# A change to a kernel

A Trainium2 kernel in raw Bass. Each change is traced through the code before it is run; then its result is given, and at the end why.

## The inputs

From the reference program:

~~~python
D_MODEL = 1024
BATCH = 1
SEQ = 256
DEPTH = 2
CTX_LEN = 256
GRID_W = 64
EPS = 1e-6
BR_WIDTH = D_MODEL // 2
N_BRANCH = 3
DA_SUB = 64
DA_VDIM = 2 * DA_SUB
DA_HEADS = BR_WIDTH // DA_VDIM
DA_QK = DA_HEADS * 2 * DA_SUB
BLOCK_Q = 128
ROPE_BASE = 10000.0
ROPE_NF = DA_SUB // 4
HY_WIDTH = BR_WIDTH
HY_SHORT = 3
HY_BANDS = 16
HY_EMB = 1 + 2 * HY_BANDS
HY_HIDDEN = 64
HY_TARGET = 1e-2
HY_FAST_DECAY = 0.3
HY_SLOW_DECAY = 1.5
HY_MIN_DECAY = math.log(HY_TARGET) / HY_SLOW_DECAY
HY_MAX_DECAY = math.log(HY_TARGET) / HY_FAST_DECAY
GM_WIDTH = BR_WIDTH
GM_GROUPS = 8
GM_CHUNK = 128
COL_K = 0
COL_V = COL_K + DA_QK
COL_Q = COL_V + BR_WIDTH
COL_GA = COL_Q + DA_QK
COL_HY = COL_GA + BR_WIDTH
COL_GB = COL_HY + 3 * HY_WIDTH
COL_GM = COL_GB + BR_WIDTH
COL_GC = COL_GM + 2 * GM_WIDTH
COL_MG = COL_GC + BR_WIDTH
COL_END = COL_MG + N_BRANCH * D_MODEL
N_HEADS = 16
HEAD_DIM = 64
ATTN_DIM = N_HEADS * HEAD_DIM
ROT_DIM = HEAD_DIM // 4
ROPE_THETA = 500000.0
D_FF = 2816
def setup_inputs(seed=0):
    out = dict(first_inputs(seed))
    for name, value in second_inputs(seed + 1).items():
        if name != "x":
            out[name + "_2"] = value
    return out
def setup_inputs(seed=0):
    import zlib
    import numpy as np
    out = dict(_drawn_inputs(seed))
    spreads = {}
    factors = {'da_lambda': 5.81,
     'da_subln': 4.72,
     'hy_short_b': 3.471,
     'gm_ln_g': 8.0,
     'gm_ln_b': 8.0,
     'gm_bs': 2.708,
     'ffn1_norm_2': 5.003,
     'mix_norm_2': 7.568,
     'ffn2_norm_2': 5.536,
     'kv_norm_2': 8.0,
     'final_norm_2': 2.722}
    for name, (base, spread) in spreads.items():
        noise = np.random.default_rng([zlib.crc32(name.encode()), seed]).standard_normal(out[name].shape)
        drawn = base * np.exp(spread * noise) if base else spread * noise
        out[name] = __import__('jax').numpy.asarray(drawn.astype(out[name].dtype))
    for name, factor in factors.items():
        out[name] = (out[name] * factor).astype(out[name].dtype)
    return out
~~~

## The kernel

This version passes the check below. Parts that the changes do not touch are left out, as marked.

~~~python
import math
from contextlib import ExitStack
import concourse.bass as bass
import numpy as np
from concourse import mybir
F32 = mybir.dt.float32
F32R = mybir.dt.float32r
ALU = mybir.AluOpType
ACT = mybir.ActivationFunctionType
AX_X = mybir.AxisListType.X
P = 128
T = 256
TT = T // P
D = 1024
KD = D // P
BR = 512
KB = BR // P
DEPTH = 2
# ... lines 19 to 23 left out
RING = 3
# ... lines 25 to 36 left out
ADA_SLOTS = 3 * D // P
ADA_TURN = 6
ADA_TURNS = ADA_SLOTS // ADA_TURN
# ... lines 40 to 42 left out
for _l in range(DEPTH):
# ... lines 44 to 60 left out
def build(nc, weights, x_in, ctx_in, cols_in, consts_in, filter_consts_in, layer_in, filter_in, lam_in, out):
# ... lines 62 to 74 left out
    dram_pass = [ADA_SLOTS, 2 * ADA_SLOTS + PASS_SLOTS]
    stretch("ada0", 0, ADA_SLOTS)
    stretch("pass0", dram_pass[0], PASS_SLOTS)
    stretch("pass1", dram_pass[0], MERGE_AT)
    stretch("pass1_merge", None, MERGE_SLOTS + ADA_SLOTS)
# ... lines 80 to 99 left out
    with ctx:
        def sb(name, shape, dt=F32):
            return ctx.enter_context(nc.sbuf_tensor(name, shape, dt))
        def sem(name):
            return ctx.enter_context(nc.semaphore(name))
# ... lines 105 to 109 left out
        cx = sb("cx", [P, KD, T])
# ... lines 111 to 119 left out
        consts = sb("consts", [P, nconsts])
        layer = sb("layer", [P, nlayer])
        spec_re = sb("spec_re", [P, DEPTH, 2, BR])
        spec_im = sb("spec_im", [P, DEPTH, 2, BR])
        spec_ny = sb("spec_ny", [P, DEPTH, BR])
# ... lines 125 to 130 left out
        mod = sb("mod", [P, DEPTH, 24, 2])
        gain = sb("gain", [P, DEPTH, KD, 2])
        gate = sb("gate", [P, DEPTH, KD, 2])
# ... lines 134 to 138 left out
        def const(name):
            a, b = const_at[name]
            return consts[:, a:b]
# ... lines 142 to 179 left out
        fil = scratch(0, DEPTH * nfilter).rearrange("p (l n) -> p l n", l=DEPTH)
        arg = scratch(2304, 512).rearrange("p (l n) -> p l n", l=DEPTH)
        turns = scratch(2816, 512).rearrange("p (l n) -> p l n", l=DEPTH)
        hid1 = scratch(3328, 512).rearrange("p (l n) -> p l n", l=DEPTH)
        hid2 = scratch(3840, 512).rearrange("p (l n) -> p l n", l=DEPTH)
        lam_rows = scratch(4608, 512).rearrange("p (l n) -> p l n", l=DEPTH)
        fconsts = scratch(5120, nfconsts)
# ... lines 187 to 197 left out
            a, b = filter_at[name]
            return fil[0:rows, l, a:b]
        def fconst(name):
            a, b = fconst_at[name]
            return fconsts[:, a:b]
        neg_max = stat[:, 0:8]
        mx = stat[:, 8:16]
        den = stat[:, 16:24]
        rden = stat[:, 24:32]
        head_ss = stat[:, 32:40]
        head_rt = stat[:, 40:48]
        head_rs = stat[:, 48:56]
        ln_sum = stat[:, 64:66]
        ln_ss = stat[:, 66:68]
        ln_rt = stat[:, 68:70]
        ln_rs = stat[:, 70:72]
        dots = stat[:, 72:74]
        dot_exp = stat[:, 74:76]
        lam = stat[:, 76:77]
        wden = stat[:, 80:82]
        signal = stat[:, 82:83]
        by_layer = stat[:, 84:88].rearrange("p (l n) -> p l n", l=DEPTH)
        neg_lam = by_layer[:, :, 0:1]
        subln_g = by_layer[:, :, 1:2]
        raw_loaded = [sem(f"raw_loaded{r}") for r in range(RING)]
        w_hi_ready = sem("w_hi_ready")
        w_lo_ready = sem("w_lo_ready")
        w_used = sem("w_used")
        consts_loaded = sem("consts_loaded")
# ... lines 227 to 232 stand in the diff
        cond_act = sem("cond_act")
        cond_hi = sem("cond_hi")
        cond_ready = sem("cond_ready")
        ada_rows_ready = sem("ada_rows_ready")
        ada_turned = sem("ada_turned")
        ada_taken = sem("ada_taken")
        fil_mm = sem("fil_mm")
        fil_arg = sem("fil_arg")
        fil_sin = sem("fil_sin")
        fil_h = sem("fil_h")
        fil_sq = sem("fil_sq")
        fil_rt = sem("fil_rt")
        fil_taken = sem("fil_taken")
        cols_loaded = sem("cols_loaded")
        lam_dots = sem("lam_dots")
        lam_exp = sem("lam_exp")
        src_ready = sem("src_ready")
        sq_ready = sem("sq_ready")
        ms_ready = sem("ms_ready")
        rt_ready = sem("rt_ready")
        norm_v = sem("norm_v")
        norm_hi = sem("norm_hi")
        norm_lo = sem("norm_lo")
        dve_evac = sem("dve_evac")
        act_evac = sem("act_evac")
        tap_ready = sem("tap_ready")
        rope_in = sem("rope_in")
# ... lines 260 to 308 left out
        def at(value, i, per):
            return value if i is None else i * per + value
# ... lines 311 to 316 left out
        def sources(p):
            return cx if ON_CTX[p] else x
# ... lines 319 to 336 left out
        def _(sp):
            def load(n, d, i=None, per=RING, dper=RING):
                r = n % RING
                if i is not None:
                    src = weights[bass.ds(i * dper + d, 1)].rearrange("o p n -> (o p) n")
                    sp.wait_ge(w_lo_ready, i * per + (n - RING + 1))
                else:
                    src = weights[d]
                    if n >= RING:
                        sp.wait_ge(w_lo_ready, n - RING + 1)
                sp.dma_start(raw[:, r, :], src).then_inc(raw_loaded[r], 16)
            for n0, d0, count in stretches:
                if d0 is None:
                    dm, da = dram_pass[0] + MERGE_AT, dram_pass[1] - ADA_SLOTS
                    with sp.Fori(0, 4) as i:
                        for b in range(3):
                            for j in range(2):
                                load(n0 + 5 * b + j, da + 2 * b + j, i, 15, ADA_TURN)
                            for j in range(3):
                                load(n0 + 5 * b + 2 + j, dm + 3 * b + j, i, 15, 9)
                    continue
                first = RING if n0 == 0 else 0
                for j in range(first):
                    load(n0 + j, d0 + j)
                turns_ = (count - first) // RING
                if turns_ > 1:
                    with sp.Fori(0, turns_) as i:
                        for j in range(RING):
                            load(n0 + first + j, d0 + first + j, i)
                    first += turns_ * RING
                for j in range(first, count):
                    load(n0 + j, d0 + j)
# ... lines 369 to 380 stand in the diff
            pool.dma_start(layer[:, :], layer_in[1]).then_inc(layer_loaded, 16)
            pool.wait_ge(out_ready, KD)
            pool.dma_start(out, normed).then_inc(out_stored, 16)
            pool.wait_ge(out_stored, 16)
        @block.tensor
        def _(pe):
            def mm3(dst, hi, lo, m_hi_, m_lo_, first, last, **kw):
                pe.matmul(dst, hi, m_hi_, start=first, stop=False, **kw)
                pe.matmul(dst, hi, m_lo_, start=False, stop=False, **kw)
                return pe.matmul(dst, lo, m_hi_, start=False, stop=last, **kw)
            def slot_ready(c, i, per):
                pe.wait_ge(w_lo_ready, at(c + 1, i, per))
            def project(c, dst, i=None, per=0, tiles=None, hi=h_hi, lo=h_lo, nk=KD):
                slot_ready(c, i, per)
                r = c % RING
                for kk in range(nk):
                    if tiles is not None:
                        pe.wait_ge(*tiles(kk))
                    w = slice(kk * P, kk * P + P)
                    mm = mm3(dst, w_hi[:, r, w], w_lo[:, r, w], hi[:, kk, :], lo[:, kk, :],
                             kk == 0, kk == nk - 1)
                mm.then_inc(w_used, 1)
            def pair(c, bank, i=None, per=0, tiles=None, hi=h_hi, lo=h_lo):
                project(c, PS[:, bank, 0:T], i, per, tiles, hi, lo)
                project(c + 1, PS[:, bank, T:2 * T], i, per, None, hi, lo)
            def token_pair(c, bank, hi=h_hi, lo=h_lo):
                slot_ready(c, None, 0)
                slot_ready(c + 1, None, 0)
# ... lines 409 to 416 left out
                mm.then_inc(w_used, 2)
            def norm(nid):
                bank = NORM_BANK(nid)
                for c in range(4):
                    pe.wait_ge(sq_ready, 4 * MS_ORDER.index(nid) + c + 1)
                    for kk in (2 * c, 2 * c + 1):
                        mm = pe.matmul(PS[:, bank, 0:T], ones[:, :], squares_of(nid)[:, kk, :], start=(kk == 0),
                                       stop=(kk == KD - 1))
                mm.then_inc(ms_ready, 1)
            def normed_tiles(nid_lo):
                return lambda kk: (norm_lo, KD * nid_lo + kk + 1)
            def ada(c, turn, m, banks, i=None):
                per = 0 if i is None else MERGE_TURN
                if m == 1 and turn > 0:
                    pe.wait_ge(ada_taken, at(turn, i, 1))
                if m == 2:
                    pe.wait_ge(ada_rows_ready, at(3 * turn + 1, i, 3))
                dst = PS[0:4, banks[m % 2], 0:T]
                for half in range(2):
                    slot_ready(c + half, i, per)
                    r = (c + half) % RING
                    for j in range(4):
                        kk, w = 4 * half + j, slice(j * T, (j + 1) * T)
                        pe.matmul(dst, c_parts[:, kk, :], w_hi[:, r, w], start=(kk == 0), stop=False)
                        mm = pe.matmul(dst, c_parts[:, kk, :], w_lo[:, r, w], start=False, stop=(kk == KD - 1))
                    mm.then_inc(w_used, 1)
            def ada_turn(turn, bank, i=None):
                pe.wait_ge(ada_rows_ready, at(3 * turn + 3, i, 3))
                for j in range(6):
                    mm = pe.matmul(PS[:, bank, 2 * j:2 * j + 2], ada_rows[0:4, j * P:(j + 1) * P], col("ada_sum", 0, 2)[0:4, :],
                                   start=True, stop=True)
                mm.then_inc(ada_turned, 1)
# ... lines 449 to 455 stand in the diff
                        lhs, rhs = filt(l, "w1", 33), fconst("filter_z")[0:33, :]
                    else:
                        pe.wait_ge(fil_sin, l + 1)
                        lhs, rhs = filt(l, "w2", 64), hid1[0:64, l, :]
                    pe.matmul(PS[0:64, 4 + 2 * n + l, 0:T], lhs, rhs, start=True, stop=True).then_inc(fil_mm, 1)
            def filter_taps(l):
                pe.wait_ge(fil_sin, DEPTH + l + 1)
                if l == 1:
                    pe.wait_ge(fil_taken, 1)
                for d in range(2):
                    for t in range(TT):
# ... lines 467 to 477 stand in the diff
                dft_n = fconst("dft_nyq").rearrange("p (t f) -> p t f", t=TT)
                for f in range(2):
                    for t in range(TT):
                        pe.matmul(PS[:, 4 + f, :], dft_c[:, t, f * P:(f + 1) * P], h_sum[:, t, :],
                                  start=(t == 0), stop=(t == 1))
                for f in range(2):
                    for t in range(TT):
                        pe.matmul(PS[:, 6 + f, :], dft_s[:, t, f * P:(f + 1) * P], h_dif[:, t, :],
                                  start=(t == 0), stop=(t == 1))
                for t in range(TT):
                    mm = pe.matmul(PS[:, 3, :], dft_n[:, t, :], h_sum[:, t, :], start=(t == 0), stop=(t == 1))
                mm.then_inc(fil_mm, 1)
            def rotate(n, perm):
                pe.wait_ge(rope_in, n + 1)
                if n >= 1:
                    pe.wait_ge(rope_out, n)
                pe.matmul(PS[:, MISC, :], const(perm), rope_raw[:, n % 2, :], start=True,
                          stop=True).then_inc(rope_rot, 1)
            def scores(p, n):
                h, qt = n // 2, n % 2
                if n >= 1:
                    pe.wait_ge(p_ready, 8 * p + n)
                kt = key_tiles(p)
                for m in range(2):
                    s = slice(SUB * m, SUB * m + SUB)
                    for g in range(len(kt) // 2):
                        base = 0 if kt[2 * g] == 0 else 4
# ... lines 505 to 507 left out
            def turn(p, n):
# ... lines 509 to 524 left out
            def keys_queries(p, nid_lo, behind_second=None):
# ... lines 526 to 528 left out
                for j in range(4):
# ... lines 530 to 534 left out
                    if j == 1 and behind_second is not None:
                        norm(behind_second)
# ... lines 537 to 540 left out
            def run_pass(p):
# ... lines 542 to 544 left out
                for n in range(8):
# ... lines 546 to 559 left out
                    turn(p, n)
# ... lines 561 to 615 left out
                with pe.Fori(0, 4) as i:
                    for b in range(3):
# ... lines 618 to 628 left out
                        mm.then_inc(w_used, 1)
                        pair(c + 1, 2 * b + 1, i, per)
                    if p == 1:
                        ada_turn(ADA_TURNS, 7, i)
# ... lines 633 to 644 left out
            def down(c, s, f, i, per, last):
# ... lines 646 to 651 left out
                mm.then_inc(w_used, 1)
            def ffn(n, nid_lo):
# ... lines 654 to 657 left out
                def gate_up(c, s, i, base, tiles=None):
                    pe.wait_ge(gu_free, base if i is None else i * 2 + base)
                    pair(c, 2 * s, i, 12, tiles)
                    pair(c + 2, 2 * s + 1, i, 12)
                def downs(c, s, i, base, last=False):
                    pe.wait_ge(act_ready, base if i is None else i * 2 + base)
# ... lines 664 to 710 left out
                    turn2(n, unit)
                    if unit + 2 < 8:
                        scores2(n, unit + 2)
                    values2(n, unit)
            def projected(c0, n0, npairs, nid_lo):
                for j in range(npairs):
                    if j >= 2:
                        pe.wait_ge(rope_in, n0 + j - 1)
                    pair(c0 + 2 * j, j % 2, tiles=normed_tiles(nid_lo) if j == 0 else None)
                    if j >= 1:
                        rotate(n0 + j - 1, "perm_b")
            def values_projected(c0, n0, taken_):
                for j in range(4):
                    if j < 2:
                        pe.wait_ge(rope_in, n0 + j)
                    else:
                        pe.wait_ge(qkv_evac, taken_ + j - 1)
                    token_pair(c0 + 2 * j, j % 2)
                    if j == 0:
                        rotate(n0, "perm_b")
            def out_proj(n, event, name):
                c0 = start[name]
                for j in range(4):
                    if j >= 2:
                        pe.wait_ge(src_ready, 4 * event + j - 1)
                    pair(c0 + 2 * j, 4 + j % 2, hi=g_hi, lo=g_lo,
                         tiles=(lambda kk: (o2_ready, 8 * n + kk + 1)) if j == 0 else None)
# ... lines 738 to 754 stand in the diff
            branch_sum(0, 0)
            norm(2)
            for j in range(1, 4):
                branch_sum(0, j)
            keys_queries(1, 1, behind_second=1)
            run_pass(1)
            branch_sum(1, 0)
            norm(4)
            for j in range(1, 4):
                branch_sum(1, j)
            ctx_keys(2)
            norm(3)
            ctx_values()
            norm(5)
            keys_queries(2, 3)
            run_pass(2)
            for j in range(4):
                branch_sum(2, j)
            norm(6)
            norm(7)
            ffn(0, 4)
            norm(8)
            projected(start["qkv0"], 8, 8, 5)
            values_projected(start["qkv0"] + 16, 15, 0)
            pe.wait_ge(rope_out, 16)
            pe.wait_ge(qkv_evac, 4)
            attention2(0)
            out_proj(0, 7, "wo0")
            norm(9)
            ffn(1, 6)
            norm(10)
            projected(start["kv"], 16, 4, 7)
            values_projected(start["kv"] + 8, 19, 4)
            norm(11)
            ffn(2, 8)
            norm(12)
            projected(start["q1"], 20, 4, 9)
            rotate(23, "perm_b")
            pe.wait_ge(rope_out, 24)
            attention2(1)
            out_proj(1, 10, "wo1")
            norm(13)
            ffn(3, 10)
            norm(14)
        @block.scalar
        def _(act):
            chain = [0]
            def link(ins):
                chain[0] += 1
                ins.then_inc(act_chain, 1)
                act.wait_ge(act_chain, chain[0])
            def split(c, i=None, per=0):
                if i is None and c >= TOTAL:
                    return
                r = c % RING
                if i is None:
                    act.wait_ge(raw_loaded[r], 16 * (c // RING + 1))
                    if c >= RING:
                        act.wait_ge(w_used, c - RING + 1)
                else:
                    act.wait_ge(raw_loaded[r], i * (16 * per // RING) + 16 * (c // RING + 1))
                    act.wait_ge(w_used, i * per + (c - RING + 1))
                nc.scalar.activation(w_hi[:, r, :], raw[:, r, :], ACT.Copy).then_inc(w_hi_ready, 1)
            def splits(c, n=2):
                for j in range(n):
                    split(c + j + RING)
# ... lines 821 to 827 stand in the diff
                                         ACT.Square).then_inc(sq_ready, 1)
            def root(nid):
                act.wait_ge(ms_ready, MS_ORDER.index(nid) + 1)
                nc.scalar.activation(rt, PS[:, NORM_BANK(nid), 0:T], ACT.Sqrt, bias=eps[:, 0:1]).then_inc(rt_ready, 1)
            def norm(nid, src, event=None):
                squares(nid, src, event)
                root(nid)
            def high(nid_lo, shift=None, hi=h_hi):
                for kk in range(KD):
                    act.wait_ge(norm_v, KD * nid_lo + kk + 1)
                    if shift is None:
                        ins = nc.scalar.activation(hi[:, kk, :], normed_of(nid_lo)[:, kk, :], ACT.Copy)
                    else:
                        ins = nc.scalar.activation(hi[:, kk, :], normed_of(nid_lo)[:, kk, :], ACT.Identity, bias=shift(kk))
                    ins.then_inc(norm_hi, 1)
            def sines(n):
                for l in range(DEPTH):
                    act.wait_ge(fil_arg, DEPTH * n + l + 1)
                    nc.scalar.activation((hid1, hid2)[n][0:64, l, :], arg[0:64, l, :], ACT.Sin).then_inc(fil_sin, 1)
            def tap_squares(l):
                act.wait_ge(fil_h, l + 1)
                nc.scalar.activation(h_sq[:, :, :, :], hw[:, :, :, :], ACT.Square).then_inc(fil_sq, 1)
            def tap_roots(l):
                act.wait_ge(fil_mm, [6, 9][l])
                nc.scalar.activation(conv_rt, PS[:, 2, :], ACT.Sqrt, scale=float(D)).then_inc(fil_rt, 1)
            def lambdas():
                for l in range(DEPTH):
                    act.wait_ge(lam_dots, l + 1)
                    nc.scalar.activation(dot_exp, dots, ACT.Exp).then_inc(lam_exp, 1)
# ... lines 857 to 871 left out
            def taps(p, j):
                l = LAYER_OF[p]
                act.wait_ge(w_used, start[f"pass{p}"] + part["hy"] + 2 * j + 2)
# ... lines 875 to 886 left out
            def keys_queries(p, behind_second=None, src=None, event=None):
                c0 = start[f"pass{p}"]
                splits(c0)
                if behind_second is not None:
                    squares(behind_second, src, event)
                splits(c0 + 2)
                if behind_second is not None:
                    root(behind_second)
                splits(c0 + 4, 4)
                splits(c0 + part["v"])
            def run_pass(p):
# ... lines 898 to 910 left out
                for j in range(2):
                    act.wait_ge(w_used, c0 + part["gu"] + 2 * j + 2)
                    nc.scalar.activation(gu[:, 2 * j:2 * j + 2, :], PS[:, j, :], ACT.Gelu).then_inc(act_evac, 1)
                for j in range(2):
                    act.wait_ge(w_used, c0 + part["gv"] + 2 * j + 2)
# ... lines 916 to 918 left out
                def gates(name, b):
                    for j in range(2):
                        c = c0 + part[name] + 2 * j
                        act.wait_ge(w_used, c + 2)
# ... lines 923 to 937 left out
                with act.Fori(0, 4) as i:
                    for b in range(3):
# ... lines 940 to 943 left out
                        act.wait_ge(w_used, i * per + (c + 3))
# ... lines 945 to 947 left out
                act.wait_ge(w_used, start[f"pass{p}_wo"])
# ... lines 949 to 951 left out
            def ffn(n):
                c0 = start[f"ffn{n}"]
                def post(c, s, i, base, sbase):
                    for j in range(3):
                        split(c + j + RING, i, 12)
                    act.wait_ge(gu_free, base if i is None else i * 2 + base)
                    act.wait_ge(w_used, c + 4 if i is None else i * 12 + (c + 4))
# ... lines 959 to 972 left out
                    post(c, pr % 2, None, g + pr + 1, 0)
                    downs(c + 4, None)
                downs(c0 + FFN_SLOTS - 2, None)
            def exps2(n, unit):
                b = unit % 2
                act.wait_ge(nm2_ready, 8 * n + unit + 1)
                for h in range(2):
                    m = 4 * b + h
                    nc.scalar.activation(probs2[:, b, h, 0:P], biased[:, b, h, 0:P], ACT.Exp,
                                         bias=neg_max[:, m:m + 1], accum_out=den[:, m:m + 1])
                    ins = nc.scalar.activation(probs2[:, b, h, P:SEG], biased[:, b, h, P:SEG], ACT.Exp,
                                               bias=neg_max[:, m + 2:m + 3], accum_out=den[:, m + 2:m + 3])
                ins.then_inc(p2_ready, 1)
            def take_turned2(n, unit):
                act.wait_ge(turned2, 8 * n + unit + 1)
                nc.scalar.activation(probs2_t[:, unit % 2, :, :], PS[:, TURN:TURN + 2, 0:SEG], ACT.Copy).then_inc(p2t_ready, 1)
            def heads_high(n, unit):
                act.wait_ge(pv2_done, 8 * n + unit + 1)
                nc.scalar.activation(g_hi[:, unit, :], PS[:, 6, 0:T], ACT.Copy).then_inc(o2_hi, 1)
            def attention2(n):
                exps2(n, 0)
                for unit in range(8):
                    if unit + 1 < 8:
                        exps2(n, unit + 1)
                    take_turned2(n, unit)
                    heads_high(n, unit)
            act.wait_ge(ones_ready, 1)
            act.wait_ge(cols_loaded, 16)
# ... lines 1001 to 1019 stand in the diff
            splits(start["pass0_wo"])
            root(2)
            splits(start["pass0_wo"] + 2, 6)
            act.wait_ge(w_used, start["pass1"])
            high(1, lambda kk: mod[:, 0, kk, 0:1])
            keys_queries(1, 1, branch_out, OUT_EVENT[0])
            run_pass(1)
            squares(4, cx, 1)
            splits(start["pass1_wo"])
            root(4)
            high(2, lambda kk: mod[:, 1, kk, 1:2], g_hi)
            splits(start["pass1_wo"] + 2, 6)
            squares(3, branch_out, OUT_EVENT[1])
            splits(start["ctx_k"], 4)
            root(3)
            splits(start["ctx_v"], 4)
            norm(5, x, 3)
            high(3, lambda kk: mod[:, 1, kk, 0:1])
            keys_queries(2)
            run_pass(2)
            splits(start["pass2_wo"], 8)
            norm(6, branch_out, OUT_EVENT[2])
            norm(7, x, 5)
            high(4)
            ffn(0)
            norm(8, x, 6)
            high(5)
            splits(start["qkv0"], 24)
            attention2(0)
            splits(start["wo0"], 8)
            norm(9, x, 7)
            high(6)
            ffn(1)
            norm(10, x, 8)
            high(7)
            splits(start["kv"], 16)
            norm(11, x, 8)
            high(8)
            ffn(2)
            norm(12, x, 9)
# ... lines 1060 to 1063 left out
            norm(13, x, 10)
            high(10)
            ffn(3)
            norm(14, x, 11)
        @block.vector
        def _(dve):
# ... lines 1070 to 1075 left out
            def split(c, i=None, per=0):
                if i is None and c >= TOTAL:
                    return
                r = c % RING
                dve.wait_ge(w_hi_ready, c + 1 if i is None else i * per + (c + 1))
                V.tensor_tensor(w_lo[:, r, :], raw[:, r, :], f32(w_hi[:, r, :]), ALU.subtract).then_inc(w_lo_ready, 1)
            def splits(c, n=2):
                for j in range(n):
                    split(c + j + RING)
# ... lines 1085 to 1087 left out
            def norm_split(nid, nid_lo, src, g, shift=None, hi=h_hi, lo=h_lo):
                norm_rstd(nid)
                def scale_(kk):
                    V.scalar_tensor_tensor(normed_of(nid_lo)[:, kk, :], src[:, kk, :], g(kk), rstd, ALU.mult,
                                           ALU.mult).then_inc(norm_v, 1)
                def low(kk):
                    dve.wait_ge(norm_hi, KD * nid_lo + kk + 1)
                    if shift is None:
                        ins = V.tensor_tensor(lo[:, kk, :], normed_of(nid_lo)[:, kk, :], f32(hi[:, kk, :]), ALU.subtract)
                    else:
                        ins = V.scalar_tensor_tensor(lo[:, kk, :], normed_of(nid_lo)[:, kk, :], shift(kk), f32(hi[:, kk, :]),
                                                     ALU.add, ALU.subtract)
                    ins.then_inc(norm_lo, 1)
                scale_(0)
                scale_(1)
                for kk in range(KD):
                    if kk + 2 < KD:
                        scale_(kk + 2)
                    low(kk)
            def post_norm(p, nid):
                dst = sources(p)
                l, w = LAYER_OF[p], 1 if ON_CTX[p] else 0
                norm_rstd(nid)
                for kk in range(KD):
                    ins = V.scalar_tensor_tensor(branch_out[:, kk, :], branch_out[:, kk, :], gate[:, l, kk, w:w + 1], rstd,
                                                 ALU.mult, ALU.mult)
                link(ins)
                for c in range(4):
                    s = slice(2 * c, 2 * c + 2)
                    V.tensor_tensor(dst[:, s, :], dst[:, s, :], branch_out[:, s, :], ALU.add).then_inc(src_ready, 1)
            def ada_piece(c, turn, m, banks, i=None):
                per = 0 if i is None else MERGE_TURN
                dve.wait_ge(w_used, at(c + 2, i, per))
                if m == 0 and turn > 0:
                    dve.wait_ge(ada_turned, at(turn, i, 1))
                V.tensor_copy(ada_rows[0:4, m * T:(m + 1) * T], PS[0:4, banks[m % 2], 0:T]).then_inc(ada_rows_ready, 1)
            def ada_take(turn, bank, i=None):
# ... lines 1125 to 1136 stand in the diff
                for w in range(2):
                    ins = V.tensor_tensor(mod[:, l, :, w], m[:, :, w], col(f"ada_b{l}", 0, 24), ALU.add)
                link(ins)
                for w in range(2):
                    V.scalar_tensor_tensor(gain[:, l, :, w], mod[:, l, KD:2 * KD, w], 1.0, col(f"norm_pre{l}", 0, KD),
                                           ALU.add, ALU.mult)
                    ins = V.tensor_tensor(gate[:, l, :, w], mod[:, l, 2 * KD:3 * KD, w], col(f"norm_post{l}", 0, KD),
                                          ALU.mult)
                link(ins)
            def sine_args(n):
                for l in range(DEPTH):
                    dve.wait_ge(fil_mm, DEPTH * n + l + 1)
                    a_ = arg[0:64, l, :]
                    t_ = turns[0:64, l, :]
                    link(V.tensor_scalar(a_, PS[0:64, 4 + 2 * n + l, 0:T], col(f"filter_b{n + 1}{l}")[0:64, :],
                                         col(f"freq{n}{l}")[0:64, :], ALU.add, ALU.mult))
                    link(V.tensor_scalar(t_, a_, 1 / (2 * math.pi), ROUND, ALU.mult, ALU.add))
                    link(V.tensor_scalar(t_, t_, -ROUND, None, ALU.add))
                    link(V.scalar_tensor_tensor(a_, t_, -TWO_PI_HI, a_, ALU.mult, ALU.add))
# ... lines 1156 to 1161 stand in the diff
                    t_ = turns[:, l, 0:2 * SUB].rearrange("p (a d) -> p a d", a=2)
                    link(V.tensor_tensor(t_, lp[:, :, 0, :], lp[:, :, 1, :], ALU.mult))
                    V.reduce_sum(dots, t_, AX_X).then_inc(lam_dots, 1)
                    dve.wait_ge(lam_exp, l + 1)
                    link(V.tensor_tensor(lam, dot_exp[:, 0:1], dot_exp[:, 1:2], ALU.subtract))
                    V.tensor_scalar(neg_lam[:, l, :], lam, -1.0, -lam_init, ALU.mult, ALU.add)
                    link(V.tensor_scalar(subln_g[:, l, :], col(f"subln{l}"), 1.0 - lam_init, None, ALU.mult))
            def filter_taps(l):
                dve.wait_ge(fil_mm, [5, 8][l])
                dec = fconst("decay").rearrange("p (t c) -> p t c", t=TT)
                for d in range(2):
                    ins = V.tensor_tensor(hw[:, d, :, :], PS[:, 4 + 2 * d:6 + 2 * d, :], dec, ALU.mult)
                link(ins)
                link(V.memset(hw[0:1, 1, 0, :], 0.0))
                V.tensor_tensor(h_sum, hw[:, 0, :, :], hw[:, 1, :, :], ALU.add)
                V.tensor_tensor(h_dif, hw[:, 0, :, :], hw[:, 1, :, :], ALU.subtract).then_inc(fil_h, 1)
            def filter_spectrum(l):
                dve.wait_ge(fil_rt, l + 1)
                link(V.reciprocal(conv_rs, conv_rt))
                dve.wait_ge(fil_mm, [7, 10][l])
                both = conv_rs.rearrange("p (o c) -> p o c", o=1).to_broadcast([P, 2, BR])
                V.tensor_tensor(spec_re[:, l, :, :], PS[:, 4:6, :], both, ALU.mult)
                V.tensor_tensor(spec_im[:, l, :, :], PS[:, 6:8, :], both, ALU.mult)
                V.tensor_tensor(spec_ny[:, l, :], PS[:, 3, :], conv_rs, ALU.mult).then_inc(fil_taken, 1)
            def rope_turn(n, dst, cos, sin):
                def two(t):
                    return const(t).rearrange("p (o t) -> p o t", o=1).to_broadcast([P, 2, T])
                dve.wait_ge(rope_rot, n + 1)
# ... lines 1190 to 1195 left out
            def take_values(c, bank, dst, done):
                dve.wait_ge(w_used, c + 2)
# ... lines 1198 to 1234 left out
            def keys_queries(p, behind_second=None):
# ... lines 1236 to 1240 left out
                for j in range(4):
                    c = c0 + 2 * j
                    if on_x:
# ... lines 1244 to 1247 left out
                        if j == 1 and behind_second is not None:
                            post_norm(*behind_second)
                    else:
                        dve.wait_ge(w_used, c + 2)
# ... lines 1252 to 1258 left out
            def run_pass(p):
# ... lines 1260 to 1331 left out
                with dve.Fori(0, 4) as i:
# ... lines 1333 to 1349 left out
                    if p == 1:
                        ada_take(ADA_TURNS, 7, i)
# ... lines 1352 to 1354 left out
            def take_branch_sum(p, j):
                c = start[f"pass{p}_wo"] + 2 * j
                dve.wait_ge(w_used, c + 2)
# ... lines 1358 to 1360 left out
            def rope_copy(n, bank, c):
                dve.wait_ge(w_used, c + 2)
# ... lines 1363 to 1366 left out
            def ffn(n):
# ... lines 1368 to 1397 left out
                dve.wait_ge(w_used, c0 + FFN_SLOTS)
# ... lines 1399 to 1435 left out
                for j, dst in enumerate(dsts):
                    rope_copy(n0 + j, j % 2, c0 + 2 * j)
                    splits(c0 + 2 * j)
                    if j >= 1:
                        rope_turn(n0 + j - 1, dsts[j - 1], "cos_b", "sin_b")
            def values_phase(c0, n0, dst):
                for j in range(4):
                    take_values(c0 + 2 * j, j % 2, v2[:, :, j * T:(j + 1) * T], qkv_evac)
                    splits(c0 + 2 * j)
                    if j == 0:
                        rope_turn(n0, dst, "cos_b", "sin_b")
            def out_proj(name):
                c0 = start[name]
                for j in range(4):
                    s = slice(2 * j, 2 * j + 2)
                    dve.wait_ge(w_used, c0 + 2 * j + 2)
                    V.tensor_tensor(x[:, s, :], x[:, s, :], PS[:, 4 + j % 2, :].rearrange("p (k t) -> p k t", k=2),
                                    ALU.add).then_inc(src_ready, 1)
                    splits(c0 + 2 * j)
            def pairs_of(t):
                return [t[:, 2 * j:2 * j + 2, :] for j in range(4)]
            V.memset(ones[:, :], 1.0 / D)
            V.memset(zeros[:, :], 0.0)
            V.memset(eps[:, :], EPS).then_inc(ones_ready, 1)
            dve.wait_ge(cond_act, 1)
            cond = c_act[:, :].rearrange("p (k w) -> p k w", w=2)
            V.tensor_copy(c_parts[:, :, 0:2], cond).then_inc(cond_hi, 1)
            dve.wait_ge(cond_hi, 1)
# ... lines 1464 to 1479 stand in the diff
            keys_queries(0)
            run_pass(0)
            for j in range(4):
                take_branch_sum(0, j)
            norm_split(2, 1, x, lambda kk: gain[:, 0, kk, 0:1], lambda kk: mod[:, 0, kk, 0:1])
            keys_queries(1, behind_second=(0, 1))
            run_pass(1)
            mod_vectors(1)
            take_branch_sum(1, 0)
            norm_split(4, 2, cx, lambda kk: gain[:, 1, kk, 1:2], lambda kk: mod[:, 1, kk, 1:2], g_hi, g_lo)
            for j in range(1, 4):
                take_branch_sum(1, j)
            for j in range(2):
                c = start["ctx_k"] + 2 * j
                dve.wait_ge(w_used, c + 2)
                V.tensor_copy(k[:, 4 + 2 * j:6 + 2 * j, :], PS[:, j, :].rearrange("p (k t) -> p k t", k=2)).then_inc(dve_evac, 1)
                splits(c)
            post_norm(1, 3)
            for j in range(2):
                c = start["ctx_v"] + 2 * j
                take_values(c, j, v[:, 2:4, j * T:(j + 1) * T], dve_evac)
                splits(c)
            norm_split(5, 3, x, lambda kk: gain[:, 1, kk, 0:1], lambda kk: mod[:, 1, kk, 0:1])
            keys_queries(2)
            run_pass(2)
            for j in range(4):
                take_branch_sum(2, j)
# ... lines 1507 to 1534 left out
def constants():
# ... lines 1536 to 1538 left out
    def rotary(width, ang_of, perm_name, cos_name, sin_name):
        cos, sin, perm = np.ones((P, T)), np.zeros((P, T)), np.zeros((P, P))
        for i in range(P):
            found = ang_of(i % width)
            if found is None:
                continue
            ang, first, half = found
            cos[i], sin[i] = np.cos(ang), np.sin(ang)
            if first:
# ... lines 1548 to 1599 left out
def pack(inputs):
# ... lines 1601 to 1611 left out
    for l in range(DEPTH):
# ... lines 1613 to 1657 left out
    for l in range(DEPTH):
# ... lines 1659 to 1678 left out
    consts, filter_consts = constants()
    def stream(a):
        return np.ascontiguousarray(a[0].T.reshape(KD, P, T).transpose(1, 0, 2))
    return {"weights": weights, "x_in": stream(g["x"]), "ctx_in": stream(g["ctx"]),
            "cols_in": np.ascontiguousarray(np.concatenate([cols[n] for n, _ in COLUMNS], axis=1)),
            "consts_in": consts, "filter_consts_in": filter_consts, "layer_in": np.stack(layers), "filter_in": np.stack(filters),
            "lam_in": np.stack(lams)}
# ... lines 1686 to 1697 left out
~~~

## The check

Each version is built for the chip and then run in the instruction-level simulator with its race detector on. The run must end, and the outputs must be finite and agree with the reference within bounds. A version can fail by a data race, a semaphore race, a deadlock, NaN or inf, wrong values, a read of memory that it has not written, or a refusal by the build. The simulator fills memory that was never written with NaN and refuses most reads of bytes that still belong to an earlier tile.

## Change 1, to the kernel above

~~~diff
--- before.py
+++ after.py
@@ -227,6 +227,7 @@
         x_loaded = sem("x_loaded")
         layer_loaded = sem("layer_loaded")
         filter_loaded = sem("filter_loaded")
+        lam_loaded = sem("lam_loaded")
         ones_ready = sem("ones_ready")
         dve_chain = sem("dve_chain")
         act_chain = sem("act_chain")
@@ -369,12 +370,16 @@
         @block.gpsimd
         def _(pool):
             pool.dma_start(cols[:, :], cols_in).then_inc(cols_loaded, 16)
-            pool.dma_start(fconsts, filter_consts_in).then_inc(filter_loaded, 16)
             for l in range(DEPTH):
                 pool.dma_start(fil[0:64, l, :], filter_in[l]).then_inc(filter_loaded, 16)
-                pool.dma_start(lam_rows[:, l, :], lam_in[l]).then_inc(filter_loaded, 16)
+            pool.dma_start(fconsts, filter_consts_in).then_inc(filter_loaded, 16)
+            pool.wait_ge(w_used, ADA_TURN)
+            pool.dma_start(consts[:, :], consts_in).then_inc(consts_loaded, 16)
+            for l in range(DEPTH):
+                pool.dma_start(lam_rows[:, l, :], lam_in[l]).then_inc(lam_loaded, 16)
+            pool.wait_ge(w_used, 2 * ADA_TURN)
             pool.dma_start(cx[:, :, :], ctx_in).then_inc(x_loaded, 16)
-            pool.dma_start(consts[:, :], consts_in).then_inc(consts_loaded, 16)
+            pool.wait_ge(w_used, ADA_SLOTS)
             pool.dma_start(x[:, :, :], x_in).then_inc(x_loaded, 16)
             pool.dma_start(layer[:, :], layer_in[0]).then_inc(layer_loaded, 16)
             pool.wait_ge(src_ready, 16)
@@ -449,7 +454,6 @@
             def modulation(turn):
                 for m in range(3):
                     ada(ADA_TURN * turn + 2 * m, turn, m, (0, 1))
-                ada_turn(turn, 1)
             def filter_hidden(n):
                 for l in range(DEPTH):
                     if n == 0:
@@ -467,11 +471,12 @@
                         mm = pe.matmul(PS[:, 4 + 2 * d + t, :], hid2[0:64, l, t * P:(t + 1) * P],
                                        filt(l, "w3", 64)[:, d * BR:(d + 1) * BR], start=True, stop=True)
                 mm.then_inc(fil_mm, 1)
-            def filter_spectrum(l):
+            def filter_energy(l):
                 pe.wait_ge(fil_sq, l + 1)
                 for n, (d, t) in enumerate([(0, 0), (0, 1), (1, 0), (1, 1)]):
                     mm = pe.matmul(PS[:, 2, :], ones[:, :], h_sq[:, d, t, :], start=(n == 0), stop=(n == 3))
                 mm.then_inc(fil_mm, 1)
+            def filter_spectrum(l):
                 pe.wait_ge(fil_h, l + 1)
                 dft_c = const("dft_cos").rearrange("p (t f) -> p t f", t=TT)
                 dft_s = fconst("dft_sin_k").rearrange("p (t f) -> p t f", t=TT)
@@ -738,17 +743,23 @@
             pe.wait_ge(ones_ready, 1)
             pe.wait_ge(cond_ready, 1)
             modulation(0)
-            pe.wait_ge(filter_loaded, 16 * (1 + 2 * DEPTH))
+            pe.wait_ge(filter_loaded, 16 * (1 + DEPTH))
             filter_hidden(0)
+            ada_turn(0, 1)
             modulation(1)
             filter_hidden(1)
+            ada_turn(1, 1)
             modulation(2)
             filter_taps(0)
+            ada_turn(2, 1)
             modulation(3)
             pe.wait_ge(consts_loaded, 16)
+            filter_energy(0)
             filter_spectrum(0)
+            ada_turn(3, 1)
             norm(0)
             filter_taps(1)
+            filter_energy(1)
             filter_spectrum(1)
             keys_queries(0, 0)
             run_pass(0)
@@ -821,7 +832,7 @@
             def squares(nid, src, event=None):
                 for c in range(4):
                     if event is None:
-                        act.wait_ge(x_loaded, 32)
+                        act.wait_ge(x_loaded, 16 if src is cx else 32)
                     else:
                         act.wait_ge(src_ready, 4 * event + c + 1)
                     nc.scalar.activation(squares_of(nid)[:, 2 * c:2 * c + 2, :], src[:, 2 * c:2 * c + 2, :],
@@ -1001,19 +1012,20 @@
             nc.scalar.activation(c_act[:, :], col("cond", 0, 16), ACT.Silu).then_inc(cond_act, 1)
             for c in range(RING):
                 split(c)
-            splits(0, ADA_TURN)
+            splits(0, ADA_TURN + 2)
             sines(0)
-            splits(ADA_TURN, ADA_TURN)
+            splits(ADA_TURN + 2, ADA_TURN)
             sines(1)
-            splits(2 * ADA_TURN, ADA_TURN)
+            splits(2 * ADA_TURN + 2, ADA_TURN)
             tap_squares(0)
-            splits(3 * ADA_TURN, ADA_TURN)
+            splits(3 * ADA_TURN + 2, ADA_TURN - 2)
+            squares(0, cx)
             tap_roots(0)
-            norm(0, cx)
             lambdas()
+            root(0)
             tap_squares(1)
+            tap_roots(1)
             high(0, lambda kk: mod[:, 0, kk, 1:2])
-            tap_roots(1)
             keys_queries(0)
             run_pass(0)
             squares(2, x)
@@ -1125,12 +1137,11 @@
                 dve.wait_ge(ada_turned, at(turn + 1, i, 1))
                 dst = mod_raw[:, 12 * turn:12 * turn + 12] if i is None else mod_raw[:, bass.ds(i * 12, 12)]
                 V.tensor_copy(dst, PS[:, bank, 0:12]).then_inc(ada_taken, 1)
-            def modulation(turn):
-                for m in range(3):
+            def modulation(turn, first, end):
+                for m in range(first, end):
                     c = ADA_TURN * turn + 2 * m
                     splits(c)
                     ada_piece(c, turn, m, (0, 1))
-                ada_take(turn, 1)
             def mod_vectors(l):
                 dve.wait_ge(ada_taken, ADA_TURNS * (l + 1))
                 m = mod_raw[:, :].rearrange("p (f w) -> p f w", w=2)
@@ -1156,6 +1167,7 @@
                     link(V.scalar_tensor_tensor(a_, t_, -TWO_PI_LO, a_, ALU.mult, ALU.add))
                     V.tensor_scalar(a_, a_, PI_SAFE, -PI_SAFE, ALU.min, ALU.max).then_inc(fil_arg, 1)
             def lambdas():
+                dve.wait_ge(lam_loaded, 16 * DEPTH)
                 for l in range(DEPTH):
                     lam_init = 0.8 - 0.6 * math.exp(-0.3 * l)
                     lp = lam_rows[:, l, :].rearrange("p (a b d) -> p a b d", a=2, b=2)
@@ -1464,16 +1476,23 @@
             V.tensor_tensor(c_parts[:, :, 2:4], cond, f32(c_parts[:, :, 0:2]), ALU.subtract).then_inc(cond_ready, 1)
             for c in range(RING):
                 split(c)
-            modulation(0)
+            modulation(0, 0, 3)
+            ada_take(0, 1)
+            modulation(1, 0, 1)
             sine_args(0)
-            modulation(1)
+            modulation(1, 1, 3)
+            ada_take(1, 1)
+            modulation(2, 0, 1)
             sine_args(1)
-            modulation(2)
+            modulation(2, 1, 3)
+            ada_take(2, 1)
+            modulation(3, 0, 1)
             filter_taps(0)
-            modulation(3)
+            modulation(3, 1, 3)
+            lambdas()
             filter_spectrum(0)
+            ada_take(3, 1)
             mod_vectors(0)
-            lambdas()
             filter_taps(1)
             norm_split(0, 0, cx, lambda kk: gain[:, 0, kk, 1:2], lambda kk: mod[:, 0, kk, 1:2])
             filter_spectrum(1)
~~~

### Trace

1. The hunks in order.
   - Semaphores: new `lam_loaded`.
   - Pool: filter rows and `fconsts` load first. `consts` and `lam_rows` follow `w_used >= 6`, `cx` follows `w_used >= 12`, and `x` and `layer` follow `w_used >= 24`. `lam_rows` counts on `lam_loaded`; `cx` and `x` still share `x_loaded`.
   - PE helpers: `ada_turn` leaves `modulation`; `filter_energy` (bank 2) is split from `filter_spectrum` (banks 3 to 7).
   - PE main: `filter_loaded` wait is 48; each `ada_turn(t, 1)` follows a filter stage.
   - ACT `squares`: waits 16 for `cx`, 32 for `x`.
   - ACT main: splits shifted by 2; `squares(0, cx)` before `tap_roots(0)`; `lambdas` before `root(0)`; `tap_roots(1)` before `high(0)`.
   - DVE: `modulation(turn, first, end)`, separate `ada_take`, `lambdas` waits 32 and runs before `filter_spectrum(0)`.

2. Counts of the loads. `filter_loaded` receives 2 row loads plus `fconsts`, 3 x 16 = 48, and PE waits `16 * (1 + DEPTH)` = 48, the full sum. `lam_loaded` receives 2 x 16 = 32 and DVE waits 32, also the full sum. Every contributor must land for either wait. DVE reads `decay` in `filter_taps(0)` after `fil_mm >= 5`, which PE reaches only behind its 48 wait. `dft_cos` is read behind `pe.wait_ge(consts_loaded, 16)`, and that semaphore has one load in the printed lines.

3. Can the pool gates starve someone? Gate 6 needs PE to finish turn 0, which needs `cond_ready` and weights. Gate 12 needs turn 1, which needs the filter loads and no `cx`. Gate 24 needs turn 3. `consts`, `lam_rows` and `x` are first wanted after slot 23. No cycle there.

4. Split order. RING = 3.
   - ACT `splits(0, 8)` converts slots 3 to 10; slot 10 waits `w_used >= 8`. DVE `modulation(0, 0, 3)` makes lows 3 to 8 and `modulation(1, 0, 1)` makes 9 and 10 before `sine_args(0)`. The same boundary.
   - ACT `splits(8, 6)` is 11 to 16. DVE makes 11 to 14, then 15 and 16, before `sine_args(1)`.
   - ACT `splits(14, 6)` is 17 to 22. DVE makes 17 to 20, then 21 and 22, before `filter_taps(0)`.
   - ACT `splits(20, 4)` is 23 to 26, as is the last DVE modulation.
   Slots 0 to 26 appear once each on both engines, and PE can use slots 6 and 7 (count 8) before the sine stage needs anything further.

5. Bank 1 and `ada_rows`. PE `ada_turn(0, 1)` waits `ada_rows_ready >= 3`, so DVE has read both banks. In turn 1, m = 1 reuses bank 1 only after `ada_taken >= 1`, incremented by the copy out. DVE m = 0 overwrites `ada_rows` after `ada_turned >= 1`. For turn 3 the counts are `ada_rows_ready >= 12` and `ada_taken >= 3`. The final `ada_take(3, 1)` waits `ada_turned >= 4`, then `mod_vectors(0)` wants `ada_taken >= 4`. These close.

6. Filter counts. Hidden layers give `fil_mm` 2 and 4, taps(0) 5, energy(0) 6, spectrum(0) 7, taps(1) 8, energy(1) 9, spectrum(1) 10. `[6, 9]`, `[5, 8]` and `[7, 10]` match. Energy(1) waits `fil_sq >= 2`, which ACT produces after `tap_roots(0)` read bank 2.

7. Does early `lambdas` deadlock? DVE waits `lam_exp` before `filter_spectrum(0)`; ACT reaches `lambdas` after `tap_roots(0)`, needing `fil_mm >= 6`. PE reaches 6 after `modulation(3)`, `consts_loaded` and `fil_sq >= 1`, none of which is behind DVE `lambdas`. `tap_roots(1)` needs PE energy(1), which needs `fil_taken >= 1` and `fil_sq >= 2`, neither behind `high(0)`. `conv_rt` is overwritten there only after `fil_h >= 2`, which DVE issues after `filter_spectrum(0)` read it. No cycle.

8. The earlier `squares(0, cx)`. Formerly `sq_ready` came after `tap_roots(0)`, so PE `norm(0)` followed that read of bank 2. Now it does not. `NORM_BANK(0)` is in the left-out lines, as is the placement of `squares_of(0)` relative to `h_sq`. Whether either overlaps is not settled by the printed code.

9. The `x_loaded` wait. ACT runs `act.wait_ge(x_loaded, 16 if src is cx else 32)`. The increments are `pool.dma_start(cx[:, :, :], ctx_in).then_inc(x_loaded, 16)` and `pool.dma_start(x[:, :, :], x_in).then_inc(x_loaded, 16)`. Is the `cx` transfer known complete before the `x` transfer may start counting? Between them Pool only does `pool.wait_ge(w_used, ADA_SLOTS)`, 24. PE increments `w_used` from weight work, which does not read `cx` and does not wait on `x_loaded`. So nothing orders `cx` landing before `x` is issued.

10. Is the waiter perhaps past its wait before `x` is issued? ACT's last split before `squares(0, cx)` is slot 26, whose wait is `w_used >= 26 - 3 + 1 = 24`. That is exactly Pool's gate for `x`. So ACT reaches the 16 wait only when Pool is already allowed to issue `x`; both transfers can be in flight at the wait.

11. Does the same issuing queue save it? The Trainium skill's page "DMA: Bandwidth & Descriptors" says that a transfer's 16 counts come from SDMA engines finishing independently, and that two DMAs in flight on one semaphore can satisfy a threshold with the later one's early counts before the earlier has landed. It also says that transfers on one queue are not ordered in completion. Thus 16 can be, for example, 12 from `cx` and 4 from `x`, and ACT then squares `cx` partitions that have not arrived. The old wait of 32 demanded both whole transfers and was immune. `squares(2, x)` still waits 32 and is sound.

12. Neighbouring shared semaphores compare as follows. `layer_loaded` issues its second load after `src_ready >= 16`, and `raw_loaded` has one semaphore per ring slot with reload behind `w_lo_ready`. Only `x_loaded` has a partial wait with an unfenced second increment.

13. Weighing. Ring order, turn order, banks 0 and 1, and filter counts all close. The unseen bank and scratch overlap of step 8 stays open. The visible fault is the partial wait at 16, which increments of two unordered transfers can meet. In time, `cx` has a head start of two turns and will often have landed, so values may come out right on a given schedule; the ordering is nonetheless absent, and a race detector looks at ordering. The forecast is a semaphore race on `x_loaded`, with some chance that same-queue transfers are treated as ordered and the version passes.

Verdict before the run: it fails with a semaphore race (chance of passing: 30 in 100).

### Result

The version failed with a semaphore race.

~~~text
SemaphoreRace: Activation (I-12313) waits for semaphore $107 x_loaded >= 16, which can be met by Pool (I-813) (incremented it to 16) and also by Pool (I-815) (incremented it to 32): on hardware the wait may pass after either.
~~~

## Trying a fix

Step 9 found it: I-813, the `cx` load, takes `x_loaded` to 16, and I-815, the `x` load, can also meet ACT's wait for 16. Pool must see the full first 16 before issuing `x`; a Pool wait keeps every existing threshold.

~~~diff
--- before.py
+++ after.py
@@ -381,4 +381,5 @@
             pool.dma_start(cx[:, :, :], ctx_in).then_inc(x_loaded, 16)
             pool.wait_ge(w_used, ADA_SLOTS)
+            pool.wait_ge(x_loaded, 16)
             pool.dma_start(x[:, :, :], x_in).then_inc(x_loaded, 16)
             pool.dma_start(layer[:, :], layer_in[0]).then_inc(layer_loaded, 16)
~~~

All increments by the `x` load now follow the 16 that ACT's first wait counts, so they cannot stand in for `cx`. The `cx` transfer needs nothing behind Pool's new wait, so no deadlock arises, and 32 still means both. The remaining risk is step 8: earlier `squares(0, cx)` may share storage or a bank with the filter work, an overlap that this race could have hidden. A pass is more likely than not. Chance of passing: 72 in 100.

The patched version passed the check.

The run confirms the cause and the forecast: with Pool waiting `x_loaded` at 16, the race is gone and none that it hid shows, though the patched version was not run on a chip. The patch cures the fault, because the `x` counts cannot begin until `cx` has landed. It keeps all of the change and gives up one overlap: `x`, and the `layer` load behind it, can no longer be issued while `cx` is in flight. A separate semaphore for `cx` would mend it too and keep that overlap.

## Why change 1 failed

The rule that decides the case is in the Trainium skill's DMA page: two in-flight DMAs that share a semaphore can pass a threshold with the later one's early engine counts. Before the change ACT waited for 32, the sum of both loads, so neither could stand in for the other. By that page a chip can be harmed: ACT could square `cx` partitions not yet loaded. No chip run is shown.

The trace in hindsight. Steps 9 to 11 decided it, and they hold: the shared `x_loaded`, the gate of 24 that says nothing about `cx`, and slot 26's wait, equal to that gate. The message settles step 13's doubt about same-queue order: the checker does not treat the two loads as ordered. Step 8 rested on left-out lines for `NORM_BANK(0)` and `squares_of(0)`; the patched version keeps `squares(0, cx)` before `tap_roots(0)` and passes, so the simulator reports no fault there. The recounts of `filter_loaded` (48), `lam_loaded` (32), `fil_mm` and slots 0 to 26 hold.

To carry over. When a wait on a semaphore shared by two DMAs asks for less than their sum, in order to know that the first has landed, check that something waits for the first transfer to land before the second is issued; otherwise give each its own semaphore.
